# A change to a kernel

A Trainium2 kernel in raw Bass. Each change is traced through the code before it is run; then its result is given, and at the end why.

## The inputs

From the reference program:

~~~python
D_MODEL = 1024
BATCH = 1
SEQ = 1024
DEPTH = 1
DEC_BATCH = 8
DEC_SEQ = 1
PAST_LEN = 8192
PAGE_SIZE = 128
EPS = 1e-6
Q_BLOCK = 128
MLA_HEADS = 8
MLA_NOPE = 64
MLA_ROPE = 32
MLA_V = 64
Q_LORA = 256
KV_LORA = 128
ROPE_BASE = 10000.0
MLA_SCALE = (MLA_NOPE + MLA_ROPE) ** -0.5
DSA_HEADS = 8
DSA_HEAD_DIM = 64
DSA_SCALE = DSA_HEAD_DIM ** -0.5
IDX_HEADS = 8
IDX_DIM = 64
IDX_TOPK_MAX = 256
REL_BUCKETS = 32
REL_MAX_DIST = 128
N_EXPERTS = 64
TOP_K = 6
N_GROUPS = 8
TOPK_GROUPS = 4
D_EXPERT = 256
D_SHARED = 256
ROUTED_SCALE = 2.5
EXPERT_BLOCK = 128
MLA_OUT = MLA_HEADS * MLA_V
DSA_OUT = DSA_HEADS * DSA_HEAD_DIM
MIX_WIDTH = MLA_OUT + DSA_OUT
IN_SIZES = (Q_LORA, KV_LORA, MLA_ROPE, DSA_OUT, DSA_OUT, DSA_OUT, IDX_HEADS * IDX_DIM, IDX_DIM, IDX_HEADS)
D_IN = Q_LORA + KV_LORA + MLA_ROPE + 3 * DSA_OUT + IDX_HEADS * IDX_DIM + IDX_DIM + IDX_HEADS
kernel_name = 'hymba_mla_dsa_moe_adaln_step'
~~~

## The kernel

This version passes the check below. Parts that the changes do not touch are left out, as marked.

~~~python
import math
from contextlib import ExitStack
import numpy as np
import concourse.bass as bass
from concourse import mybir
F32 = mybir.dt.float32
I32 = mybir.dt.int32
U32 = mybir.dt.uint32
BF16 = mybir.dt.bfloat16
ALU = mybir.AluOpType
ACT = mybir.ActivationFunctionType
AX = mybir.AxisListType
RMAX = bass.bass_isa.ReduceOp.max
P = 128
D = 1024
KD = D // P
SEQ, NS, PAST, PAGE = 1024, 8, 8192, 128
NT = SEQ // P
NTOK = SEQ + NS
NPG = PAST // PAGE
EPS = 1e-6
H, NOPE, ROPE, VD = 8, 64, 32, 64
# ... lines 23 to 25 left out
DSA_SCALE = 64 ** -0.5
TOPK = 256
NB_REL = 32
NE, TK, NG, TKG, DE = 64, 6, 8, 4, 256
# ... lines 30 to 36 left out
NQ = -(-(NE + (NTOK * TK - NE) // GRP) // 4)
NQ += NQ % 2
NBLK = 2 * NQ
# ... lines 40 to 46 left out
def shape_constants():
# ... lines 48 to 62 left out
    c["fresh_neg"] = np.where(i % 64 == 63, 0.0, NEG)
    bucket = np.array([t5_bucket(255 - y) for y in range(384)])
    c["rel_onehot"] = (bucket[None, :] == i)
    thr = [min(x for x in range(0, 200) if t5_bucket(x) >= k) for k in range(1, NB_REL)]
# ... lines 67 to 80 stand in the diff
            ep[p, s, 2 * s + p // 8] = 1.0
    c["to_pair"] = ep.reshape(P, NS // 2 * NS)
    c["seq_of"] = (np.minimum(i // 8, 8) == np.arange(NS)[None, :])
    row = np.arange(P)
# ... lines 85 to 112 left out
def build(nc, T):
    root = ExitStack()
    with root:
        sem_cache = {}
        def sem(name):
            if name not in sem_cache:
                sem_cache[name] = nc.alloc_semaphore(name)
            return sem_cache[name]
        stage_name = [""]
        def alloc(ctx):
            def sb(name, shape, dt=F32):
                return ctx.enter_context(nc.sbuf_tensor(stage_name[0] + name, shape, dt))
            def ps(name, dt=F32):
                return ctx.enter_context(nc.psum_tensor(stage_name[0] + name, [P, 512], dt))
            return sb, ps
        sb, _ = alloc(root)
        K = sb("K", [P, CONST.shape[1]])
        G = {"K": K, "c": lambda k: K[:, CONST_AT[k][0]:CONST_AT[k][0] + CONST_AT[k][1]]}
# ... lines 131 to 136 left out
        G["loads"] = sb("loads", [1, 4 * NQ], I32)
        G["nblk"] = sb("nblk", [1, 2], I32)
        G["list"] = sb("list", [P, NBLK], I32)
        G["pages"] = sb("pages", [P, NS // 2], I32)
# ... lines 141 to 146 stand in the diff
            if st is stage_ada:
                weights_in = root.enter_context(ExitStack())
# ... lines 149 to 152 left out
            with ExitStack() as ctx:
                st(nc, T, G, sem, *alloc(ctx))
# ... lines 155 to 157 left out
            nc.clear_and_free_semaphores(list(sem_cache.values()))
            nc.all_engine_barrier()
            sem_cache.clear()
def serial(eng, s):
    n = [0]
    def link(ins):
        n[0] += 1
        ins.then_inc(s, 1)
        eng.wait_ge(s, n[0])
    return link
def stage_ada(nc, T, G, sem, sb, ps):
    K, c = G["K"], G["c"]
    NB3 = 6 * D // 2048
    NW = 3
    cs = sb("cs", [NC9, D])
    sc = sb("sc", [NC9, D])
# ... lines 174 to 181 left out
    s_k, s_c, s_w, s_b = sem("ada_const"), sem("ada_c"), [sem(f"ada_w{i}") for i in range(NW)], sem("ada_b")
    s_sc, s_cT, s_cTs, s_mm, s_mod, s_out, s_z = (sem("ada_" + n) for n in ("silu", "cT", "cTs", "mm", "mod", "out", "z"))
    s_tr, s_gt, s_v = sem("ada_tr"), sem("ada_gt"), sem("ada_v")
# ... lines 185 to 209 left out
        def _(act):
            act.wait_ge(s_c, 64)
            act.activation(sc[:, :], cs[:, :], ACT.Sigmoid).then_inc(s_sc, 1)
            act.wait_ge(s_w[(KD - 1) % NW], 16 * ((KD - 1) // NW + 1))
            for (a, b), s in zip(in_cols(), G["s_win"]):
                act.dma_start(G["Win"][:, :, a:b], T["w_in"][0, :, a:b].rearrange("(k p) n -> p k n", p=P)).then_inc(s, 16)
# ... lines 216 to 264 left out
def tiles():
    return [(t, P if t < NT else NS) for t in range(NT + 1)]
def token_rows(prompt, sample, t):
    return prompt[t * P:(t + 1) * P, :] if t < NT else sample
def stage_in(nc, T, G, sem, sb, ps):
    c = G["c"]
    NTT = NT + 1
    order = [0, 1, 2, 3, NT, 4, 5, 6, 7]
    R_ = [P if i < NT else NS for i in order]
# ... lines 274 to 279 left out
    st, epst = sb("st", [P, 4, NTT]), sb("epst", [P, 1])
# ... lines 281 to 296 left out
    pq, pk, pv = [ps("mq0"), ps("mq1")], ps("mk"), ps("mv")
    pA = pv
    cols = in_cols()
    s_ss, s_rs, s_xn, s_t, s_h, s_p, s_e, s_eps, s_b, s_w2, s_v = (
        sem("in_" + n) for n in ("ss", "rstd", "xn", "t", "h", "p", "evac", "eps", "b", "weights", "v"))
    s_x, s_wc, s_cs = sem("in_x"), G["s_win"], [sem("in_cs0"), sem("in_cs1")]
    s_o, s_qT, s_ckT, s_q, s_root, s_rooted, s_rows, s_tT, s_te, s_rd, s_vc = (
        sem("mx_" + n) for n in ("o", "qT", "ckT", "q", "root", "rooted", "rows", "tT", "te", "stored", "vm"))
# ... lines 305 to 534 left out
            def link(ins):
                go(ins)
                dve.wait_ge(s_v, done[0])
# ... lines 538 to 631 left out
    ctxw, sbw, _ = scoped(nc)
    with ctxw:
        W = sbw("W", [P, U.shape[1]], I32)
        ctx, sb1, ps1 = scoped(nc)
        with ctx:
            prompt_scores(nc, T, G, sem, sb1, ps1, U, W, FIRST, widths, at)
        ctx, sb1, ps1 = scoped(nc)
        with ctx:
            sample_mla(nc, T, G, sem, sb1, ps1, G["pagef"], W, thr, FIRST, widths, at)
    ctx, sb1, ps1 = scoped(nc)
# ... lines 642 to 654 left out
    rb, rb31, vb = sb("rb", [NB_REL, H]), sb("rb31", [NB_REL, H]), sb("vrel", [H, 384])
    pS = [[[ps(f"iS{i}{a}{b}") for b in range(2)] for a in range(2)] for i in range(2)]
    s_k, s_wi, s_q, s_s, s_r, s_a, s_v, s_rel, s_bd, s_bv, s_bo, s_bt = (
        sem("ix_" + n) for n in ("k", "wi", "q", "s", "relu", "acc", "v", "rel", "biasd", "biasv", "biaso", "biast"))
# ... lines 659 to 738 left out
def attend(nc, T, G, sem, sb, ps, U, thr, FIRST, widths, at):
    c = G["c"]
    bias = sb("bias", [P, H, 2 * P])
# ... lines 742 to 745 left out
    qd = [sb(f"qdt{i}", [P, 4, P]) for i in range(2)]
    open_row = sb("open_row", [P, SEQ])
    mb = [sb(f"mb{i}", [P, H, 2 * P]) for i in range(2)]
    S = [[sb(f"S{i}{a}", [P, SEQ]) for a in range(2)] for i in range(2)]
# ... lines 750 to 752 left out
    mx, sm, rs = sb("mx", [P, 2, 2]), sb("sm", [P, 2, 2]), sb("rs", [P, 2, 2])
    mxp = sb("mxp", [P, 2, 2, 4])
    eq, rank, ones = sb("eq", [P, SEQ]), sb("rank", [P, SEQ]), sb("onecol", [P, 1])
# ... lines 756 to 758 left out
    pO = [ps("aO0"), ps("aO1")]
    names = ("S", "nm", "P", "T", "evd", "eva", "O", "on", "row", "mb", "rs", "mx", "v", "fin", "bi")
    s_S, s_nm, s_P, s_T, s_evd, s_eva, s_O, s_on, s_row, s_mb, s_rs, s_mx, s_v, s_fin, s_bi = (sem("at_" + n) for n in names)
    s_q, s_out = [sem("at_q0"), sem("at_q1")], [sem("at_o0"), sem("at_o1")]
    pieces = [(0, 1), (1, 2), (2, 4), (4, 8)]
    s_kv, s_vv = ([sem(f"at_{n}{x}") for x in range(len(pieces))] for n in ("k", "v"))
# ... lines 765 to 782 left out
    with nc.Block() as block:
# ... lines 784 to 925 left out
        def _(dve):
# ... lines 927 to 975 left out
            def norm(n):
# ... lines 977 to 981 left out
                dve.tensor_tensor(O[i % 2][:, 4 * g + p, :], pO[n % 2][:, 0:P], RB[n % 2][:, :], ALU.mult).then_inc(s_on, 1)
# ... lines 983 to 995 left out
def scoped(nc):
    ctx = ExitStack()
    def sb(name, shape, dt=F32):
        return ctx.enter_context(nc.sbuf_tensor(name, shape, dt))
    def ps(name, w=512):
# ... lines 1001 to 1016 stand in the diff
    NG = NP2 * NQ
# ... lines 1018 to 1030 left out
    s_pg, s_q, s_idx, s_qt, s_qb, s_T, s_evd, s_eva, s_S, s_R, s_v, s_z, s_wx, s_wc, s_ws, s_sd = (
        sem("di_" + n) for n in ("pg", "q", "idx", "qt", "qb", "T", "evd", "eva", "S", "R", "v", "z", "wx", "wc", "ws", "sd"))
    s_k = [sem(f"di_k{i}") for i in range(NKI)]
    idx_rows = T["cache_idx_k"][0].rearrange("n (j s) d -> (n j) (s d)", j=NQ)
    fresh = T["o11"].rearrange("l b s d -> (l b s) d")
    with nc.Block() as block:
        @block.sync
        def _(sp):
            sp.dma_start(pages[:, :], T["page_table"].rearrange("(a b) p -> (b p) a", b=2), allow_slow_non_contiguous=True).then_inc(s_pg, 16)
            qi = T["p"][SEQ:NTOK, C_QI:C_QI + 512].rearrange("b (h d) -> b h d", h=H)
            for a in range(2):
                sp.dma_start(qr[:, :, a, :], qi).then_inc(s_q, 16)
            sp.dma_start(wf[:, :], T["wi"][SEQ:NTOK, :]).then_inc(s_q, 16)
            sp.dma_start(fk[:, :], fresh).then_inc(s_q, 16)
        @block.gpsimd
        def _(pool):
            pool.wait_ge(s_idx, 1)
            for g in range(NG):
                if g >= NKI:
                    pool.wait_ge(s_T, 4 * (g - NKI + 1))
                if g >= 4:
                    pool.wait_ge(s_k[(g - 4) % NKI], 16 * ((g - 4) // NKI + 1))
                pool.indirect_dma_start(out=KI[g % NKI][:, :, :].rearrange("p s d -> p (s d)"), out_offset=None, in_=idx_rows,
                                        in_offset=bass.IndirectOffsetOnAxis(ap=idx[:, g // NQ, g % NQ:g % NQ + 1], axis=0)).then_inc(s_k[g % NKI], 16)
# ... lines 1055 to 1170 left out
def sample_mla(nc, T, G, sem, sb, ps, pagef, W, thr, FIRST, widths, at):
# ... lines 1172 to 1177 left out
    NKR = 4
    KC = [sb(f"KC{i}", [P, 16, ROPE]) for i in range(NKR)]
    KF = [sb(f"KF{i}", [P, ROPE]) for i in range(2)]
    LT = [sb(f"LT{i}", [P, 512]) for i in range(3)]
# ... lines 1182 to 1200 left out
    tmp, orow = SQ_[0:64, 0, :], SQ_[0:NS, 1, :]
# ... lines 1202 to 1205 left out
    pO, pF, pD, pC = pN[:, 256:384], pN[:, 384:400], pN[:, 400:416], pN[:, 416:416 + NP2]
# ... lines 1207 to 1210 left out
     s_S, s_fin, s_mx, s_am, s_M, s_ex, s_pv, s_on, s_o2, s_tm, s_g, s_rr, s_ot, s_nc, s_or) = (sem("dm_" + n) for n in names)
    s_l = [sem(f"dm_l{j}") for j in range(8)]
    s_kr, s_f = [sem(f"dm_kr{j}") for j in range(NKR)], [sem("dm_f0"), sem("dm_f1")]
    NSEL = NT - FIRST
    SD = G["SD"]
# ... lines 1216 to 1218 left out
    ujunk, sjunk, wide = sb("ujunk", [P, SEQ], BF16), sb("sjunk", [P, NSL], BF16), sb("wide", [P, SEQ])
# ... lines 1220 to 1223 left out
    s_ct, s_nb, s_cv, s_sc, s_zr, s_zd = (sem("dm_" + n) for n in ("ct", "nb", "cv", "sc", "zr", "zd"))
# ... lines 1225 to 1266 left out
    with nc.Block() as block:
# ... lines 1268 to 1486 left out
        def _(dve):
# ... lines 1488 to 1638 left out
            for u, (pr, ch, k, cnt) in enumerate(uses):
                cg = 9 * pr + ch
                if k >= 0:
                    n = slots_in(cg)
                    for a in range(cnt):
# ... lines 1644 to 1646 left out
                        if kn in picks:
                            uses_ = tau // 3 + 1
                            lo = (n - 1) - tau
                            src = pK[kn % 3][:, 256 + base(tau):256 + base(tau) + 16 * uses_].rearrange("p (s w) -> p s w", w=16)
                            dve.tensor_copy(numc[cg % 2][:, lo:n:3, :], src).then_inc(s_nc, 1)
                        dve.tensor_reduce(ssqc[cg % 2][:, n - 1 - tau, :], SQ[kn % 4].rearrange("p (h d) -> p h d", h=H),
                                          AX.X, ALU.add).then_inc(s_red, 1)
# ... lines 1654 to 1667 left out
                    u_join()
            dve.wait_ge(s_o2, 1)
# ... lines 1670 to 1676 stand in the diff
    junk = sb("zj", [P, NP2, NSL], BF16)
    thr = G["thr"]
    cnt, need, pre = (sb("z" + n, [P, NP2]) for n in ("cnt", "need", "pre"))
    eq, rank, ones = sb("zeq", [P, NP2, NSL]), sb("zrank", [P, NP2, NSL]), sb("zones", [P, NSL])
# ... lines 1681 to 1684 left out
    key, row = sb("zkey", [P, NSL]), sb("zrow", [P, NSL])
    lst = sb("zlst", [32, NP2, 32])
# ... lines 1687 to 1693 stand in the diff
            def total(n, w):
                pe.wait_ge(s_c, n + 1)
                pe.matmul(pC[:, 0:NP2], c(w), cnt[:, :], start=True, stop=True).then_inc(s_p, 1)
# ... lines 1697 to 1699 left out
            for pr in range(NP2):
                pe.wait_ge(s_ab, pr + 1)
# ... lines 1702 to 1704 left out
                m.then_inc(s_l, 1)
            pe.wait_ge(s_i, 32)
            pe.transpose(pG[:, 0:16], ld[0][:, :], c("ident")[0:16, 0:16])
# ... lines 1708 to 1726 stand in the diff
            def count(op, by):
                for pr in range(NP2):
                    x = by if isinstance(by, float) else by[:, pr:pr + 1]
                    link(dve.tensor_scalar(junk[:, pr, :], SD[:, pr, :], x, 0.0, op, ALU.add, accum_out=cnt[:, pr:pr + 1]))
            link(dve.memset(ones[:, :], 1.0))
            count(ALU.is_gt, thr)
            dve.sem_inc(s_c, 1)
            dve.wait_ge(s_p, 1)
# ... lines 1735 to 1739 left out
            dve.sem_inc(s_c, 1)
            dve.wait_ge(s_p, 2)
# ... lines 1742 to 1764 left out
            for pr in range(NP2):
# ... lines 1766 to 1769 left out
                if pr >= 2:
                    dve.wait_ge(s_l, pr - 1)
# ... lines 1772 to 1779 left out
                dve.sem_inc(s_ab, 1)
            dve.wait_ge(s_l, NP2)
            dve.tensor_copy(lst[:, :, :].rearrange("p a b -> p (a b)"), pL[0:32, 0:NP2 * 32]).then_inc(s_lc, 1)
            dve.wait_ge(s_t, 1)
# ... lines 1784 to 1897 stand in the diff
    Wo = sb("Wo", [P, KD, D])
    Wr = sb("Wr", [P, KD, NE])
    mod = {n: (sb("r_" + n, [P, D]), sb("rs_" + n, [NS, D])) for n in ("ga", "sf", "cf")}
    gf = sb("gfr", [P, D])
    mi = sb("mi", [NS, D])
    xi = [sb(f"xi{i}", [P, D]) for i in range(2)]
    x1 = G["z"]
    h2 = [sb(f"h2{i}", [P, D]) for i in range(2)]
    mT = [sb(f"mT{i}", [P, KD, P]) for i in range(2)]
# ... lines 1907 to 1912 stand in the diff
    s_in, s_xi, s_st = [sem("ou_i0"), sem("ou_i1")], [sem("ou_xi0"), sem("ou_xi1")], [sem("ou_s0"), sem("ou_s1")]
    s_w = [sem("ou_w0"), sem("ou_w1")]
    xp, xs = T["x_prompt"][0], T["x_sample"].rearrange("b s d -> (b s) d")
    with nc.Block() as block:
        @block.sync
        def _(sp):
            def constants():
                for j, n in ((2, "ga"), (3, "sf"), (4, "cf")):
                    sp.dma_start(mod[n][0][:, :], T["mod"][NS:NC9, j * D:(j + 1) * D].to_broadcast([P, D])).then_inc(s_m, 16)
# ... lines 1922 to 1957 stand in the diff
            def out(t, R):
                if t < NT:
                    pe.wait_ge(s_in[t % 2], 16 * (t // 2 + 1))
                else:
                    pe.wait_ge(s_mte, 1)
                if t:
                    pe.wait_ge(s_x1, 2 * t)
                for n in range(2):
                    if t == 0:
                        pe.wait_ge(s_w[n], 16)
                    for k in range(KD):
                        m = pe.matmul(pY[n][0:R, :], mT[t % 2][:, k, 0:R], Wo[:, k, n * 512:(n + 1) * 512], start=(k == 0), stop=(k == KD - 1))
                    m.then_inc(s_y, 1)
            def route(t, R):
                pe.wait_ge(s_h, t + 1)
# ... lines 1973 to 1979 left out
                if t:
                    pe.wait_ge(s_lg, t)
# ... lines 1982 to 1991 stand in the diff
        @block.scalar
        def _(act):
            def mt():
                act.wait_ge(s_mt, 1)
# ... lines 1996 to 2001 stand in the diff
                        act.wait_ge(s_r, t)
                    act.activation(hT[:, 4 * n:4 * n + 4, 0:R], pT[n][:, :].rearrange("p (k r) -> p k r", k=4)[:, :, 0:R], ACT.Copy).then_inc(s_hte, 1)
            act.wait_ge(s_z, 1)
            for t, R in tiles():
# ... lines 2006 to 2011 left out
                    act.wait_ge(s_ss, t)
# ... lines 2013 to 2025 stand in the diff
                link(dve.scalar_tensor_tensor(out=A[a][0:R, :], in0=A[a][0:R, :], scalar=1.0, in1=gf[0:R, :], op0=ALU.add, op1=ALU.mult))
            for t, R in tiles():
                a = 0 if t < NT else 1
                if t >= 2:
                    dve.wait_ge(s_st[t % 2], 16 * (t // 2))
                    dve.wait_ge(s_ht, 2 * (t - 1))
                if t == NT:
                    link(dve.memset(h2[t % 2][:, :], 0.0))
# ... lines 2034 to 2039 stand in the diff
                if t:
                    dve.wait_ge(s_r, t)
                    dve.tensor_copy(lg[0:P, t - 1, :], pR[0:P, 0:NE]).then_inc(s_lg, 1)
                dve.wait_ge(s_rt, t + 1)
                link(dve.reciprocal(st[0:R, 2, t:t + 1], st[0:R, 1, t:t + 1]))
# ... lines 2045 to 2050 stand in the diff
    c, lg = G["c"], G["lg"]
    NTT = NT + 1
    sh = [P, NTT, NE]
    SC, BI, S1, S2, SEL, GT, SV = (sb("g" + n, sh) for n in ("SC", "BI", "S1", "S2", "SEL", "GT", "SV"))
    br, ones, tot, car, pre = sb("gbr", [P, NE]), sb("gone", [P, NE]), sb("gtot", sh), sb("gcar", sh), sb("gpre", sh)
    m1, m2, cn, gr = (sb("g" + n, [P, NTT, NG]) for n in ("m1", "m2", "cn", "gr"))
    pw, pe2 = sb("gpw", [P, NTT, NG, NG]), sb("gpe", [P, NTT, NG, NG])
    top, need, sums = sb("gtop", [P, NTT, 8]), sb("gneed", [P, NTT]), sb("gsum", [P, NTT])
    nb, nbi, be = sb("gnb", [P, NE]), sb("gnbi", [P, NE], I32), sb("gbe", [P, NE])
# ... lines 2060 to 2068 left out
    pB, pD, pE, pL = pZ[:, 0:64], pZ[:, 64:128], pZ[:, 128:256], pZ[:, 256:256 + NBLK]
    WG, WD = sb("hWG", [P, KD, 2 * DE]), sb("hWD", [P, 2, D])
    X, Y = [sb(f"hX{i}", [P, D]) for i in range(2)], [sb(f"hY{i}", [P, D]) for i in range(2)]
# ... lines 2072 to 2079 left out
    s_in, s_v, s_sg, s_sel, s_cnt, s_eb, s_AB, s_lt, s_m = (sem("gd_" + n) for n in names)
# ... lines 2081 to 2339 left out
        def _(sp):
            for v in range(4):
                sp.dma_start(G["loads"][0:1, v * NQ:(v + 1) * NQ], G["expert"][v:v + 1, 0:NQ]).then_inc(s_m, 16)
            sp.dma_start(G["nblk"][0:1, 0:1], G["expert"][4:5, 0:1]).then_inc(s_m, 16)
            sp.wait_ge(s_m, 80)
# ... lines 2345 to 2349 left out
    X = [sb(f"{pre}X{i}", [P, D]) for i in range(4)]
# ... lines 2351 to 2358 left out
    s_ix, s_xt, s_xe, s_gu, s_sg, s_a1, s_a, s_at, s_ate, s_y, s_ye, s_k = (sem(pre + n) for n in names)
    s_w, s_wd, s_x = ([sem(f"{pre}{n}{i}") for i in range(4)] for n in ("w", "wd", "x"))
    s_st = [sem(f"{pre}st{i}") for i in range(2)]
# ... lines 2362 to 2371 left out
        def _(sp):
            def weights(i, j):
                load = [sp.value_load(G["loads"][0:1, bass.ds(i * 2 + (v * NQ + j), 1)], min_val=0, max_val=2 * NE - 1) for v in range(4)]
                for v in range(4):
                    sp.wait_ge(s_gu, i * 4 + (2 * j + v // 2 + 3))
                    sp.dma_start(WG[v][:, :, :], T["w_e_gu"][0, bass.ds(load[v] % NE, 1)].rearrange("a (k p) n -> p (a k) n", p=P),
                                 cond=load[v] >= NE, bounds_check="skip_entire_dma").then_inc(s_w[v], 16)
                for v in range(4):
                    sp.wait_ge(s_y, i * 8 + (4 * j + 2 * (v // 2) + 5))
                    sp.dma_start(WD[v][:, :, :], T["w_e_down"][0, bass.ds(load[v] % NE, 1)].rearrange("a (k p) n -> p (a k) n", p=P),
                                 cond=load[v] >= NE, bounds_check="skip_entire_dma").then_inc(s_wd[v], 16)
            run(sp, weights)
        @block.gpsimd
        def _(pool):
            def gather(i, q):
                for u in range(2):
                    b = 2 * q + u
                    pool.wait_ge(s_xt, (i * 4 + b) * 2 + 1)
                    pool.tensor_copy(ix[b][:, :], G["list"][:, bass.ds(i * 4 + b, 1)]).then_inc(s_ix, 1)
                    pool.wait_ge(s_ix, i * 4 + b + 1)
                    pool.sem_inc(s_k, 1)
                    pool.indirect_dma_start(out=X[b][:, :], out_offset=None, in_=T["h2"],
                                            in_offset=bass.IndirectOffsetOnAxis(ap=ix[b][:, 0:1], axis=0)).then_inc(s_x[b], 16)
            run(pool, gather)
# ... lines 2396 to 2507 left out
        def _(sp):
            pairs = sp.value_load(G["nblk"][0:1, 0:1], min_val=1, max_val=NQ)
            for u in range(2):
                sp.wait_ge(s_st[u], pairs * 16 + 16)
            sp.sem_inc(s_z, 1)
# ... lines 2513 to 2522 left out
    s_m, s_v, s_w, s_p, s_t, s_a, s_z, s_o = (sem("cb_" + n) for n in ("m", "v", "w", "p", "t", "a", "z", "o"))
# ... lines 2524 to 2527 left out
        def _(sp):
            sp.dma_start(gf[:, :], T["mod"][NS:NC9, 5 * D:6 * D].to_broadcast([P, D])).then_inc(s_m, 16)
            sp.dma_start(gfs[:, :], T["mod"][0:NS, 5 * D:6 * D]).then_inc(s_m, 16)
            for t, R in tiles():
                sp.wait_ge(s_z, t + 1)
                sp.dma_start(token_rows(y_p, y_s, t), z[0:R, t, :]).then_inc(s_o, 16)
            sp.wait_ge(s_o, 16 * (NT + 1))
        @block.gpsimd
        def _(pool):
            for t, R in tiles():
                if t >= NE_:
                    pool.wait_ge(s_p, t - NE_ + 1)
                    pool.wait_ge(s_a, t - NE_ + 1)
                for k in list(range(NV, TK)) + list(range(NV)):
                    pool.indirect_dma_start(out=E[t % NE_][0:R, k, :], out_offset=None, in_=T["yblk"],
                                            in_offset=bass.IndirectOffsetOnAxis(ap=G["slot"][0:R, t, k:k + 1], axis=0)
                                            ).then_inc((s_ev if k < NV else s_ep)[t % NE_], 16)
        @block.scalar
        def _(act):
            for t, R in tiles():
                if t >= 2:
                    act.wait_ge(s_p, t - 1)
                for k in range(NV, TK):
                    a = act.activation(W[t % 2][0:R, k - NV, 0:R], c("ident")[0:R, 0:R], ACT.Copy, scale=G["gate"][0:R, t, k:k + 1])
                a.then_inc(s_w, 1)
        @block.tensor
        def _(pe):
            for t, R in tiles():
                pe.wait_ge(s_w, t + 1)
                pe.wait_ge(s_ep[t % NE_], 16 * (TK - NV) * (t // NE_ + 1))
                if t >= 2:
                    pe.wait_ge(s_t, t - 1)
                for n in range(2):
                    for k in range(NV, TK):
                        m = pe.matmul(pS[t % 2][n][0:R, :], W[t % 2][0:R, k - NV, 0:R], E[t % NE_][0:R, k, n * 512:(n + 1) * 512],
                                      start=(k == NV), stop=(k == TK - 1))
                m.then_inc(s_p, 1)
# ... lines 2565 to 2598 left out
    arrays, T = {}, {}
# ... lines 2600 to 2602 left out
        T[name] = nc.dram_tensor(f"in_{name}", a.shape, mybir.dt.from_np(a.dtype), kind="ExternalInput").ap()
# ... lines 2604 to 2608 left out
        T[name] = nc.dram_tensor(f"s_{name}", shape, F32).ap()
# ... lines 2610 to 2614 left out
~~~

## The check

Each version is built for the chip and then run in the instruction-level simulator with its race detector on. The run must end, and the outputs must be finite and agree with the reference within bounds. A version can fail by a data race, a semaphore race, a deadlock, NaN or inf, wrong values, a read of memory that it has not written, or a refusal by the build. The simulator fills memory that was never written with NaN and refuses most reads of bytes that still belong to an earlier tile.

## Change 1, to the kernel above

~~~diff
--- before.py
+++ after.py
@@ -67,14 +67,16 @@
     c["rel_from"] = np.array(thr)[None, :] + np.zeros((P, 1))
     c["row8"] = np.where(i == NS, 1.0, 0.0) + np.zeros((1, P))
     hb = np.zeros((P, H, 64))
-    for p in range(64):
+    for p in range(P):
         hb[p, p % 8] = 1.0
     c["own_head"] = hb.reshape(P, 512)
-    es = np.zeros((P, NS, NS))
-    for p in range(16):
-        for s in range(NS):
-            es[p, s, s] = p < 8
-    c["to_row"] = es.reshape(P, NS * NS)
+    es = np.zeros((P, 2, NS))
+    for p in range(P):
+        for s in range(2):
+            es[p, s, 4 * s + p // 32] = p % 32 < 8
+    c["to_row"] = es.reshape(P, 2 * NS)
+    c["col7"] = np.zeros((P, 15))
+    c["col7"][:, 7] = 1.0
     ep = np.zeros((P, NS // 2, NS))
     for p in range(16):
         for s in range(NS // 2):
@@ -141,6 +143,7 @@
         G["pagef"] = sb("pagef", [P, NS // 2])
         G["SD"] = sb("SD", [P, NS // 2, PAGE + 1])
         G["thr"] = sb("sthr", [P, NS // 2])
+        G["gpos"], G["grow"] = sb("gpos", [P, 16]), sb("grow", [P, 16], I32)
         for st in (stage_ada, stage_in, stage_index, stage_prompt, stage_sample, stage_out, stage_dispatch, stage_routed,
                    stage_combine):
             stage_name[0] = st.__name__[6:] + "_"
@@ -1001,16 +1004,7 @@
         return ctx.enter_context(nc.psum_tensor(name, [P, w], F32))
     return ctx, sb, ps
 def stage_sample(nc, T, G, sem, sb, ps):
-    pagef, SD = G["pagef"], G["SD"]
-    gpos, grow = sb("gpos", [P, 16]), sb("grow", [P, 16], I32)
-    qb, kb, vb = sb("qb", [P, NS, 512]), sb("kb", [P, NS, 512]), sb("vb", [P, NS, 512])
-    rel = sb("rel", [P, NB_REL, H])
-    ctx, sb1, ps1 = scoped(nc)
-    with ctx:
-        sample_select(nc, T, G, sem, sb1, ps1, pagef, SD, gpos, grow, qb, kb, vb, rel)
-    ctx, sb1, ps1 = scoped(nc)
-    with ctx:
-        sample_dsa(nc, T, G, sem, sb1, ps1, gpos, grow, qb, kb, vb, rel)
+    sample_select(nc, T, G, sem, sb, ps, G["pagef"], G["SD"], G["gpos"], G["grow"])
 def stage_index(nc, T, G, sem, sb, ps):
     c, pages, pagef, SD = G["c"], G["pages"], G["pagef"], G["SD"]
     NP2, NQ, NKI = NS // 2, 4, 8
@@ -1670,7 +1664,7 @@
             dve.tensor_tensor(tmp, pK[0][0:64, 0:512], c("own_head")[0:64, :], ALU.mult).then_inc(s_tm, 1)
             dve.wait_ge(s_o2, 2)
             dve.tensor_copy(orow, pK[1][0:NS, 0:512]).then_inc(s_or, 1)
-def sample_select(nc, T, G, sem, sb, ps, pagef, SD, gpos, grow, qb, kb, vb, rel):
+def sample_select(nc, T, G, sem, sb, ps, pagef, SD, gpos, grow):
     c = G["c"]
     NP2, NSL = NS // 2, PAGE + 1
     NPOOL = T["cache_idx_k"].shape[1]
@@ -1687,7 +1681,7 @@
     ld = [sb("zld0", [16, P]), sb("zld1", [16, P])]
     gr = sb("zgr", [P, 16])
     pC, pL, pG = ps("zC"), ps("zL"), ps("zG")
-    s_b, s_v, s_c, s_p, s_ab, s_l, s_lc, s_o, s_i, s_t = (sem("dz_" + n) for n in ("b", "v", "c", "p", "ab", "l", "lc", "o", "i", "t"))
+    s_v, s_c, s_p, s_ab, s_l, s_lc, s_o, s_i, s_t = (sem("dz_" + n) for n in ("v", "c", "p", "ab", "l", "lc", "o", "i", "t"))
     with nc.Block() as block:
         @block.tensor
         def _(pe):
@@ -1708,19 +1702,12 @@
             pe.transpose(pG[:, 16:32], ld[1][:, :], c("ident")[0:16, 0:16]).then_inc(s_t, 1)
         @block.sync
         def _(sp):
-            kf, vf = T["o9"].rearrange("l b s h d -> (l b s) (h d)"), T["o10"].rearrange("l b s h d -> (l b s) (h d)")
-            for src, dst in ((T["qd"][SEQ:NTOK, :], qb), (kf, kb), (vf, vb)):
-                for b in range(NS):
-                    sp.dma_start(dst[:, b, :], src[b:b + 1, :].to_broadcast([P, 512])).then_inc(s_b, 16)
-            sp.dma_start(rel[:, :, :].rearrange("p k h -> p (k h)"),
-                         T["rel_bias"].rearrange("(o k) h -> o (k h)", o=1).to_broadcast([P, NB_REL * H])).then_inc(s_b, 16)
             sp.wait_ge(s_lc, 1)
             for a, n in enumerate(("dpos", "drow")):
                 sp.dma_start(T[n].rearrange("n a b -> a n b"), lst[:, :, 16 * a:16 * a + 16]).then_inc(s_o, 16)
             sp.wait_ge(s_o, 32)
             for a, n in enumerate(("dpos", "drow")):
                 sp.dma_start(ld[a][:, :], T[n].rearrange("n (s h a) b -> (n s h) (a b)", s=2, h=2)).then_inc(s_i, 16)
-            sp.wait_ge(s_b, 16 * 25)
         @block.vector
         def _(dve):
             link = serial(dve, s_v)
@@ -1784,114 +1771,6 @@
             link(dve.tensor_copy(gpos[:, :], pG[:, 0:16]))
             link(dve.tensor_scalar(gr[:, :], pG[:, 16:32], float(NPOOL * PAGE - 1), None, ALU.min))
             link(dve.tensor_copy(grow[:, :], gr[:, :]))
-def sample_dsa(nc, T, G, sem, sb, ps, gpos, grow, qb, kb, vb, rel):
-    c = G["c"]
-    KS, VS = sb("KS", [P, 16, 512]), sb("VS", [P, 16, 512])
-    rd = sb("rdd", [P, NB_REL - 1, H])
-    M = sb("yM", [P, 16, NB_REL - 1])
-    M2 = sb("yM2", [P, 16, NB_REL - 1])
-    dist, isf, notf = sb("dist", [P, 16]), sb("isf", [P, 16]), sb("notf", [P, 16])
-    S, sf = sb("yS", [P, 16, H]), sb("sf", [P, NS, H])
-    PN, PF = sb("PN", [P, 16, H]), sb("PF", [P, 16, H])
-    mx, mh = sb("ymx", [P, 16, H]), sb("ymh", [P, NS, H])
-    prod = [sb("prod0", [P, 512]), sb("prod1", [P, 512])]
-    tmp = [sb("ytmp0", [H, 512]), sb("ytmp1", [H, 512])]
-    den = sb("yden", [H, NS])
-    orow = sb("yorow", [NS, 512])
-    pO, pD, pR = [ps("yO0"), ps("yO1")], ps("yD"), ps("yR")
-    s_vv, s_v, s_m, s_M, s_p, s_e, s_o, s_n, s_r, s_c, s_st, s_dn = (
-        sem("dy_" + n) for n in ("vv", "v", "m", "M", "p", "e", "o", "n", "r", "c", "st", "dn"))
-    s_k1 = [sem(f"dy_k{j}") for j in range(16)]
-    k_rows = T["cache_dsa_k"][0].rearrange("n s h d -> (n s) (h d)")
-    v_rows = T["cache_dsa_v"][0].rearrange("n s h d -> (n s) (h d)")
-    with nc.Block() as block:
-        @block.sync
-        def _(sp):
-            sp.wait_ge(s_c, 1)
-            sp.dma_start(T["omix"][SEQ:NTOK, 512:1024], orow[:, :]).then_inc(s_st, 16)
-            sp.wait_ge(s_st, 16)
-        @block.gpsimd
-        def _(pool):
-            for j in range(16):
-                pool.indirect_dma_start(out=KS[:, j, :], out_offset=None, in_=k_rows,
-                                        in_offset=bass.IndirectOffsetOnAxis(ap=grow[:, j:j + 1], axis=0)).then_inc(s_k1[j], 16)
-            for j in range(16):
-                pool.indirect_dma_start(out=VS[:, j, :], out_offset=None, in_=v_rows,
-                                        in_offset=bass.IndirectOffsetOnAxis(ap=grow[:, j:j + 1], axis=0)).then_inc(s_vv, 16)
-            pool.wait_ge(s_m, 1)
-            pool.partition_all_reduce(mx[:, :, :].rearrange("p j h -> p (j h)"), S[:, :, :].rearrange("p j h -> p (j h)"), P, RMAX).then_inc(s_M, 1)
-        @block.scalar
-        def _(act):
-            act.wait_ge(s_m, 2)
-            act.activation(S[:, :, :], S[:, :, :], ACT.Exp).then_inc(s_e, 1)
-        @block.vector
-        def _(dve):
-            link = serial(dve, s_v)
-            link(dve.tensor_scalar(dist[:, :], gpos[:, :], -1.0, float(PAST), ALU.mult, ALU.add))
-            link(dve.tensor_scalar(isf[:, :], gpos[:, :], float(PAST), None, ALU.is_equal))
-            link(dve.tensor_scalar(notf[:, :], isf[:, :], -1.0, 1.0, ALU.mult, ALU.add))
-            link(dve.tensor_tensor(rd[:, :, :], rel[:, 1:NB_REL, :], rel[:, 0:NB_REL - 1, :], ALU.subtract))
-            n = NB_REL - 1
-            link(dve.tensor_tensor(M[:, :, :], dist[:, :].unsqueeze(2).to_broadcast([P, 16, n]),
-                                   c("rel_from").unsqueeze(1).to_broadcast([P, 16, n]), ALU.is_ge))
-            for h in range(H):
-                link(dve.tensor_tensor(M2[:, :, :], M[:, :, :], rd[:, :, h].unsqueeze(1).to_broadcast([P, 16, n]), ALU.mult))
-                link(dve.tensor_reduce(mx[:, :, h], M2[:, :, :], AX.X, ALU.add))
-            link(dve.tensor_tensor(mx[:, :, :], mx[:, :, :], rel[:, 0, :].unsqueeze(1).to_broadcast([P, 16, H]), ALU.add))
-            for b in range(NS):
-                link(dve.tensor_tensor(prod[0][:, :], kb[:, b, :], qb[:, b, :], ALU.mult))
-                link(dve.tensor_reduce(sf[:, b, :], prod[0][:, :].rearrange("p (h d) -> p h d", h=H), AX.X, ALU.add))
-            for j in range(16):
-                dve.wait_ge(s_k1[j], 16)
-                link(dve.tensor_tensor(prod[j % 2][:, :], KS[:, j, :], qb[:, j // 2, :], ALU.mult))
-                link(dve.tensor_reduce(S[:, j, :], prod[j % 2][:, :].rearrange("p (h d) -> p h d", h=H), AX.X, ALU.add))
-                link(dve.tensor_scalar(S[:, j, :], S[:, j, :], notf[:, j:j + 1], None, ALU.mult))
-                link(dve.scalar_tensor_tensor(out=S[:, j, :], in0=sf[:, j // 2, :], scalar=isf[:, j:j + 1], in1=S[:, j, :],
-                                              op0=ALU.mult, op1=ALU.add))
-            link(dve.scalar_tensor_tensor(out=S[:, :, :], in0=S[:, :, :], scalar=DSA_SCALE, in1=mx[:, :, :], op0=ALU.mult, op1=ALU.add))
-            dve.sem_inc(s_m, 1)
-            dve.wait_ge(s_M, 1)
-            m4 = mx[:, :, :].rearrange("p (b a) h -> p b a h", a=2)
-            link(dve.tensor_tensor(mh[:, :, :], m4[:, :, 0, :], m4[:, :, 1, :], ALU.max))
-            s4 = S[:, :, :].rearrange("p (b a) h -> p b a h", a=2)
-            link(dve.tensor_tensor(s4, s4, mh[:, :, :].unsqueeze(2).to_broadcast([P, NS, 2, H]), ALU.subtract))
-            dve.sem_inc(s_m, 1)
-            dve.wait_ge(s_e, 1)
-            link(dve.tensor_tensor(PN[:, :, :], S[:, :, :], notf[:, :].unsqueeze(2).to_broadcast([P, 16, H]), ALU.mult))
-            link(dve.tensor_tensor(PF[:, :, :], S[:, :, :], isf[:, :].unsqueeze(2).to_broadcast([P, 16, H]), ALU.mult))
-            dve.sem_inc(s_p, 1)
-            dve.wait_ge(s_dn, 1)
-            link(dve.reciprocal(den[:, :], pD[0:H, 0:NS]))
-            for b in range(NS):
-                dve.wait_ge(s_o, b + 1)
-                if b >= 2:
-                    dve.wait_ge(s_r, b - 1)
-                dve.scalar_tensor_tensor(out=tmp[b % 2][:, :], in0=pO[b % 2][0:H, :], scalar=den[:, b:b + 1], in1=c("own_head")[0:H, :],
-                                         op0=ALU.mult, op1=ALU.mult).then_inc(s_n, 1)
-            dve.wait_ge(s_r, NS)
-            dve.tensor_copy(orow[:, :], pR[0:NS, :]).then_inc(s_c, 1)
-        @block.tensor
-        def _(pe):
-            pe.wait_ge(s_p, 1)
-            for b in range(NS):
-                for a in range(2):
-                    m = pe.matmul(pD[0:H, b:b + 1], S[:, 2 * b + a, :], c("ones")[:, 0:1], start=(a == 0), stop=(a == 1))
-            m.then_inc(s_dn, 1)
-            pe.wait_ge(s_vv, 256)
-            def fold(b):
-                pe.wait_ge(s_n, b + 1)
-                pe.matmul(pR[0:NS, :], c("to_row")[0:H, b * NS:(b + 1) * NS], tmp[b % 2][:, :], start=(b == 0), stop=(b == NS - 1)).then_inc(s_r, 1)
-            for b in range(NS):
-                if b >= 2:
-                    pe.wait_ge(s_n, b - 1)
-                for a in range(2):
-                    j = 2 * b + a
-                    pe.matmul(pO[b % 2][0:H, :], PN[:, j, :], VS[:, j, :], start=(a == 0), stop=False)
-                    m = pe.matmul(pO[b % 2][0:H, :], PF[:, j, :], vb[:, b, :], start=False, stop=(a == 1))
-                m.then_inc(s_o, 1)
-                if b:
-                    fold(b - 1)
-            fold(NS - 1)
 TOKP = (NT + 1) * P
 def stage_out(nc, T, G, sem, sb, ps):
     c = G["c"]
@@ -1907,6 +1786,25 @@
     hT = sb("hT", [P, KD, P])
     junk, st, epst = sb("ojunk", [P, D]), sb("ost", [P, 3, NT + 1]), sb("oeps", [P, 1])
     lg = G["lg"]
+    gpos, grow = G["gpos"], G["grow"]
+    KS = [sb(f"yK{i}", [P, 512]) for i in range(4)]
+    VS = [sb(f"yV{i}", [P, 512]) for i in range(8)]
+    qb = [sb(f"yq{i}", [P, 512]) for i in range(4)]
+    q8, k8, v8 = (sb(n, [NS, 512]) for n in ("yq8", "yk8", "yv8"))
+    rel, rd = sb("yrel", [P, NB_REL, H]), sb("yrd", [P, NB_REL - 1, H])
+    M, M2 = (sb(n, [P, 16, NB_REL - 1]) for n in ("yM", "yM2"))
+    isf, notf, dist = (sb("y" + n, [P, 16]) for n in ("isf", "notf", "dist"))
+    S, bias, top, X = sb("yS", [P, 16, H]), sb("ybias", [P, 16, H]), sb("ytop", [P, NS, H]), sb("yX", [P, 16, 2 * H])
+    PN = sb("yPN", [P, 16, 32])
+    sfr, sfd = sb("ysfr", [NS, H]), sb("ysfd", [NS, NS, H])
+    tmp = [sb("ytmp0", [P, 512]), sb("ytmp1", [P, 512])]
+    rden = sb("yrden", [NS, H])
+    pO, pF = ps("yO"), ps("yF")
+    s_y8, s_rel, s_q, s_k, s_vg = sem("dy_rows"), sem("dy_rel"), [sem(f"dy_q{i}") for i in range(4)], [sem(f"dy_k{j}") for j in range(16)], [sem("dy_v0"), sem("dy_v1")]
+    s_sf, s_sfp, s_sj, s_sc, s_top, s_sub, s_exp, s_p, s_pv, s_tmp, s_den, s_fold, s_mid = (
+        sem("dy_" + n) for n in ("sf", "sfp", "sj", "sc", "top", "sub", "exp", "p", "pv", "tmp", "den", "fold", "mid"))
+    k_rows = T["cache_dsa_k"][0].rearrange("n s h d -> (n s) (h d)")
+    v_rows = T["cache_dsa_v"][0].rearrange("n s h d -> (n s) (h d)")
     pT, pM, pY, pR = [ps(f"oT{i}") for i in range(2)], ps("oM"), [ps("oY0"), ps("oY1")], ps("oR")
     names = ("m", "mt", "mte", "y", "x1", "ss", "rt", "h", "ht", "hte", "r", "lg", "v", "z", "mi")
     s_m, s_mt, s_mte, s_y, s_x1, s_ss, s_rt, s_h, s_ht, s_hte, s_r, s_lg, s_v, s_z, s_mi = (sem("ou_" + n) for n in names)
@@ -1922,36 +1820,66 @@
                     sp.dma_start(mod[n][1][:, :], T["mod"][0:NS, j * D:(j + 1) * D]).then_inc(s_m, 16)
                 sp.dma_start(gf[:, :], T["g_ffn_norm"].to_broadcast([P, D])).then_inc(s_m, 16)
                 sp.dma_start(Wr[:, :, :], T["w_router"][0].rearrange("(k p) n -> p k n", p=P)).then_inc(s_m, 16)
+            def query(b):
+                if b >= 4:
+                    sp.wait_ge(s_sj, 2 * (b - 4) + 2)
+                sp.dma_start(qb[b % 4][:, :], T["qd"][SEQ + b:SEQ + b + 1, :].to_broadcast([P, 512])).then_inc(s_q[b % 4], 16)
+            def fresh_rows():
+                sp.dma_start(rel[:, :, :].rearrange("p k h -> p (k h)"),
+                             T["rel_bias"].rearrange("(o k) h -> o (k h)", o=1).to_broadcast([P, NB_REL * H])).then_inc(s_rel, 16)
+                sp.dma_start(q8[:, :], T["qd"][SEQ:NTOK, :]).then_inc(s_y8, 16)
+                sp.dma_start(k8[:, :], T["o9"].rearrange("l b s h d -> (l b s) (h d)")).then_inc(s_y8, 16)
+                sp.dma_start(v8[:, :], T["o10"].rearrange("l b s h d -> (l b s) (h d)")).then_inc(s_y8, 16)
             for t, R in tiles():
                 if t >= 2 and t < NT:
                     sp.wait_ge(s_y, 2 * (t - 1))
                 if t < NT:
                     sp.dma_start(mT[t % 2][:, :, :], T["mixT"][:, t * P:(t + 1) * P].rearrange("(k p) s -> p k s", p=P)).then_inc(s_in[t % 2], 16)
                 if t == 0:
-                    sp.dma_start(mi[:, :], T["omix"][SEQ:NTOK, :]).then_inc(s_mi, 16)
+                    fresh_rows()
+                    sp.dma_start(mi[:, 0:512], T["omix"][SEQ:NTOK, 0:512]).then_inc(s_mi, 16)
                     for n in range(2):
                         sp.dma_start(Wo[:, :, n * 512:(n + 1) * 512], T["w_out"][0, :, n * 512:(n + 1) * 512]
                                      .rearrange("(k p) n -> p k n", p=P)).then_inc(s_w[n], 16)
                 if t >= 2:
                     sp.wait_ge(s_x1, 2 * (t - 1))
                 sp.dma_start(xi[t % 2][0:R, :], token_rows(xp, xs, t)).then_inc(s_xi[t % 2], 16)
-                if t == 1:
+                if t == 0:
+                    query(0)
+                elif t == 1:
                     constants()
+                    for b in range(1, 4):
+                        query(b)
+                elif t in (2, 3):
+                    query(2 * t)
+                    query(2 * t + 1)
         @block.gpsimd
         def _(pool):
-            for t, R in tiles():
-                pool.wait_ge(s_h, t + 1)
-                if t == NT:
-                    R2 = P
-                else:
-                    R2 = R
-                pool.dma_start(T["h2"][t * P:t * P + R2, :], h2[t % 2][0:R2, :]).then_inc(s_st[t % 2], 16)
-            pool.wait_ge(s_st[0], 16 * 5)
-            pool.wait_ge(s_st[1], 16 * 4)
+            def key(j):
+                if j >= 4:
+                    pool.wait_ge(s_sj, j - 3)
+                pool.indirect_dma_start(out=KS[j % 4][:, :], out_offset=None, in_=k_rows,
+                                        in_offset=bass.IndirectOffsetOnAxis(ap=grow[:, j:j + 1], axis=0)).then_inc(s_k[j], 16)
+            def value(j):
+                pool.indirect_dma_start(out=VS[j % 8][:, :], out_offset=None, in_=v_rows,
+                                        in_offset=bass.IndirectOffsetOnAxis(ap=grow[:, j:j + 1], axis=0)).then_inc(s_vg[j // 8], 16)
+            for j in range(4):
+                key(j)
+            pool.wait_ge(s_w[1], 16)
+            for j in range(8):
+                value(j)
+            for j in range(4, 16):
+                key(j)
+            pool.wait_ge(s_sc, 1)
+            pool.partition_all_reduce(bias[:, :, :].rearrange("p j h -> p (j h)"), S[:, :, :].rearrange("p j h -> p (j h)"), P, RMAX).then_inc(s_top, 1)
+            pool.wait_ge(s_pv, 1)
+            for j in range(8, 16):
+                value(j)
         @block.tensor
         def _(pe):
             def turn_sample():
                 pe.wait_ge(s_mi, 16)
+                pe.wait_ge(s_mid, 1)
                 for k in range(KD):
                     m = pe.transpose(pM[:, k * NS:(k + 1) * NS], mi[:, k * P:(k + 1) * P], c("ident")[0:NS, 0:NS])
                 m.then_inc(s_mt, 1)
@@ -1982,10 +1910,40 @@
                 for k in range(KD):
                     m = pe.matmul(pR[0:R, 0:NE], hT[:, k, 0:R], Wr[:, k, :], start=(k == 0), stop=(k == KD - 1))
                 m.then_inc(s_r, 1)
+            def fresh_scores():
+                pe.wait_ge(s_sf, 1)
+                pe.matmul(pM[:, 64:128], c("ones")[0:NS, :], sfd[:, :, :].rearrange("b s h -> b (s h)"), start=True, stop=True).then_inc(s_sfp, 1)
+            def values(i):
+                if i == 0:
+                    pe.wait_ge(s_p, 1)
+                    for j in range(16):
+                        m = pe.matmul(pM[0:NS, 128:128 + 2 * H], c("col7")[:, 7 - j // 2:15 - j // 2], X[:, j, :], start=(j == 0), stop=(j == 15))
+                    m.then_inc(s_den, 1)
+                else:
+                    pe.wait_ge(s_tmp, 1)
+                pe.wait_ge(s_vg[i], 128)
+                for a in range(2):
+                    for g in range(4):
+                        j = 2 * (4 * i + g) + a
+                        m = pe.matmul(pO[32 * g:32 * g + 32, :], PN[:, j, :], VS[j % 8][:, :], start=(a == 0), stop=(a == 1))
+                m.then_inc(s_pv, 1)
+            def fold():
+                pe.wait_ge(s_tmp, 2)
+                for i in range(2):
+                    m = pe.matmul(pF[0:NS, :], c("to_row")[:, i * NS:(i + 1) * NS], tmp[i][:, :], start=(i == 0), stop=(i == 1))
+                m.then_inc(s_fold, 1)
             for t, R in tiles():
+                out(t, R)
                 if t == 1:
+                    fresh_scores()
+                if t == 4:
+                    values(0)
+                if t == 5:
+                    values(1)
+                if t == 6:
+                    fold()
+                if t == 7:
                     turn_sample()
-                out(t, R)
                 if t:
                     route(*tiles()[t - 1])
             route(*tiles()[NT])
@@ -1996,6 +1954,9 @@
                 act.wait_ge(s_y, 2 * (NT - 1))
                 act.activation(mT[NT % 2][:, :, 0:NS], pM[:, 0:KD * NS].rearrange("p (k r) -> p k r", k=KD), ACT.Copy).then_inc(s_mte, 1)
             def ht(t, R):
+                act.wait_ge(s_h, t + 1)
+                R2 = P if t == NT else R
+                act.dma_start(T["h2"][t * P:t * P + R2, :], h2[t % 2][0:R2, :]).then_inc(s_st[t % 2], 16)
                 for n in range(2):
                     act.wait_ge(s_ht, 2 * t + n + 1)
                     if t:
@@ -2013,13 +1974,78 @@
                 act.activation(junk[0:R, :], x1[0:R, t, :], ACT.Square, accum_out=st[0:R, 0, t:t + 1]).then_inc(s_ss, 1)
                 act.wait_ge(s_ss, t + 1)
                 act.activation(st[0:R, 1, t:t + 1], st[0:R, 0, t:t + 1], ACT.Sqrt, scale=1.0 / D, bias=epst[0:R, 0:1]).then_inc(s_rt, 1)
+                if t == 3:
+                    act.wait_ge(s_sub, 1)
+                    act.activation(X[:, :, 0:H], S[:, :, :], ACT.Exp).then_inc(s_exp, 1)
             ht(*tiles()[NT])
+            act.wait_ge(s_st[0], 16 * 5)
+            act.wait_ge(s_st[1], 16 * 4)
         @block.vector
         def _(dve):
             link = serial(dve, s_v)
             link(dve.memset(epst[:, :], EPS))
             dve.sem_inc(s_z, 1)
             link(dve.memset(lg[:, :, :], 0.0))
+            def wide(x):
+                return x[:, :].unsqueeze(2).to_broadcast([P, 16, H])
+            def relative_bias():
+                n = NB_REL - 1
+                link(dve.memset(PN[:, :, :], 0.0))
+                link(dve.tensor_scalar(dist[:, :], gpos[:, :], -1.0, float(PAST), ALU.mult, ALU.add))
+                link(dve.tensor_scalar(isf[:, :], gpos[:, :], float(PAST), None, ALU.is_equal))
+                link(dve.tensor_scalar(notf[:, :], isf[:, :], -1.0, 1.0, ALU.mult, ALU.add))
+                link(dve.tensor_tensor(M[:, :, :], dist[:, :].unsqueeze(2).to_broadcast([P, 16, n]),
+                                       c("rel_from").unsqueeze(1).to_broadcast([P, 16, n]), ALU.is_ge))
+                dve.wait_ge(s_rel, 16)
+                link(dve.tensor_tensor(rd[:, :, :], rel[:, 1:NB_REL, :], rel[:, 0:NB_REL - 1, :], ALU.subtract))
+                for h in range(H):
+                    link(dve.tensor_tensor(M2[:, :, :], M[:, :, :], rd[:, :, h].unsqueeze(1).to_broadcast([P, 16, n]), ALU.mult))
+                    link(dve.tensor_reduce(bias[:, :, h], M2[:, :, :], AX.X, ALU.add))
+                link(dve.tensor_tensor(bias[:, :, :], bias[:, :, :], rel[:, 0, :].unsqueeze(1).to_broadcast([P, 16, H]), ALU.add))
+                dve.wait_ge(s_y8, 48)
+                link(dve.tensor_tensor(q8[:, :], q8[:, :], k8[:, :], ALU.mult))
+                link(dve.tensor_reduce(sfr[:, :], q8[:, :].rearrange("b (h d) -> b h d", h=H), AX.X, ALU.add))
+                dve.tensor_tensor(sfd[:, :, :], sfr[:, :].unsqueeze(1).to_broadcast([NS, NS, H]),
+                                  c("ident")[0:NS, 0:NS].unsqueeze(2).to_broadcast([NS, NS, H]), ALU.mult).then_inc(s_sf, 1)
+            def scores(a, b):
+                for j in range(a, b):
+                    dve.wait_ge(s_k[j], 16)
+                    dve.wait_ge(s_q[j // 2 % 4], 16 * (j // 8 + 1))
+                    link(dve.tensor_tensor(KS[j % 4][:, :], KS[j % 4][:, :], qb[j // 2 % 4][:, :], ALU.mult))
+                    dve.tensor_reduce(S[:, j, :], KS[j % 4][:, :].rearrange("p (h d) -> p h d", h=H), AX.X, ALU.add).then_inc(s_sj, 1)
+            def finish_scores():
+                dve.wait_ge(s_sj, 16)
+                link(dve.tensor_tensor(S[:, :, :], S[:, :, :], wide(notf), ALU.mult))
+                dve.wait_ge(s_sfp, 1)
+                f = pM[:, 64:128].rearrange("p (b h) -> p b h", b=NS).unsqueeze(2).to_broadcast([P, NS, 2, H])
+                link(dve.tensor_tensor(X[:, :, H:2 * H].rearrange("p (b a) h -> p b a h", a=2), f,
+                                       isf[:, :].rearrange("p (b a) -> p b a", a=2).unsqueeze(3).to_broadcast([P, NS, 2, H]), ALU.mult))
+                link(dve.tensor_tensor(S[:, :, :], S[:, :, :], X[:, :, H:2 * H], ALU.add))
+                dve.scalar_tensor_tensor(out=S[:, :, :], in0=S[:, :, :], scalar=DSA_SCALE, in1=bias[:, :, :],
+                                         op0=ALU.mult, op1=ALU.add).then_inc(s_sc, 1)
+            def subtract_top():
+                dve.wait_ge(s_top, 1)
+                m4 = bias[:, :, :].rearrange("p (b a) h -> p b a h", a=2)
+                link(dve.tensor_tensor(top[:, :, :], m4[:, :, 0, :], m4[:, :, 1, :], ALU.max))
+                s4 = S[:, :, :].rearrange("p (b a) h -> p b a h", a=2)
+                dve.tensor_tensor(s4, s4, top[:, :, :].unsqueeze(2).to_broadcast([P, NS, 2, H]), ALU.subtract).then_inc(s_sub, 1)
+            def split():
+                dve.wait_ge(s_exp, 1)
+                link(dve.tensor_tensor(PN[:, :, 0:H], X[:, :, 0:H], wide(notf), ALU.mult))
+                dve.tensor_tensor(X[:, :, H:2 * H], X[:, :, 0:H], wide(isf), ALU.mult).then_inc(s_p, 1)
+            def own(i):
+                dve.wait_ge(s_pv, i + 1)
+                dve.tensor_tensor(tmp[i][:, :], pO[:, :], c("own_head"), ALU.mult).then_inc(s_tmp, 1)
+            def sample_rows():
+                r = lambda x: x.rearrange("b (h d) -> b h d", h=H)
+                dve.wait_ge(s_den, 1)
+                link(dve.reciprocal(rden[:, :], pM[0:NS, 128:128 + H]))
+                link(dve.tensor_tensor(r(v8[:, :]), r(v8[:, :]), pM[0:NS, 128 + H:128 + 2 * H].unsqueeze(2).to_broadcast([NS, H, 64]), ALU.mult))
+                dve.wait_ge(s_fold, 1)
+                link(dve.tensor_tensor(v8[:, :], v8[:, :], pF[0:NS, :], ALU.add))
+                dve.tensor_tensor(r(mi[:, 512:1024]), r(v8[:, :]), rden[:, :].unsqueeze(2).to_broadcast([NS, H, 64]), ALU.mult).then_inc(s_mid, 1)
+            relative_bias()
+            scores(0, 2)
             dve.wait_ge(s_m, 128)
             A = mod["cf"]
             for a, R in ((0, P), (1, NS)):
@@ -2034,6 +2060,11 @@
                 dve.wait_ge(s_xi[t % 2], 16 * (t // 2 + 1))
                 for n in range(2):
                     sl = slice(n * 512, (n + 1) * 512)
+                    if n == 1:
+                        if t < 3:
+                            scores(5 * t + 2, 5 * t + 4)
+                        elif t == 3:
+                            subtract_top()
                     dve.wait_ge(s_y, 2 * t + n + 1)
                     link(dve.tensor_tensor(x1[0:R, t, sl], pY[n][0:R, :], mod["ga"][a][0:R, sl], ALU.mult))
                     dve.tensor_tensor(x1[0:R, t, sl], x1[0:R, t, sl], xi[t % 2][0:R, sl], ALU.add).then_inc(s_x1, 1)
@@ -2045,6 +2076,18 @@
                 link(dve.scalar_tensor_tensor(out=h2[t % 2][0:R, :], in0=x1[0:R, t, :], scalar=st[0:R, 2, t:t + 1], in1=A[a][0:R, :],
                                               op0=ALU.mult, op1=ALU.mult))
                 dve.tensor_tensor(h2[t % 2][0:R, :], h2[t % 2][0:R, :], mod["sf"][a][0:R, :], ALU.add).then_inc(s_h, 1)
+                if t < 3:
+                    scores(5 * t + 4, min(16, 5 * t + 7))
+                if t == 2:
+                    finish_scores()
+                elif t == 3:
+                    split()
+                elif t == 4:
+                    own(0)
+                elif t == 5:
+                    own(1)
+                elif t == 6:
+                    sample_rows()
             dve.wait_ge(s_r, NT + 1)
             dve.tensor_copy(lg[0:NS, NT, :], pR[0:NS, 0:NE]).then_inc(s_lg, 1)
 def stage_dispatch(nc, T, G, sem, sb, ps):
~~~

### Trace

1. Hunks in order.
 - Constants: `own_head` filled for 128 rows, `to_row` reshaped from 64 to 2*NS = 16 columns, `col7` of 15 columns added.
 - Build: `gpos`, `grow` move into `G`.
 - `stage_sample` calls only `sample_select`; the `qb`, `kb`, `vb`, `rel` loads and `s_b` go.
 - `sample_dsa` is deleted.
 - `stage_out` gains KS (4), VS (8), qb (4), row tiles, S, X, PN, tmp, banks `pO`, `pF` and the `dy_` semaphores.
 - SP: adds `query`, `fresh_rows`; `mi` loads only columns 0:512.
 - Pool: the h2 stores go; key and value gathers and the all-reduce come in.
 - PE: `fresh_scores`, `values`, `fold`; `turn_sample` moves from t=1 to t=7.
 - Act: h2 stores inside `ht`, an Exp at t=3.
 - DVE: the attention pieces are spread over the tile loop.

2. Constants. `es[p, s, 4*s + p//32] = p % 32 < 8` maps row 32g+h of half i to output row 4i+g. `own_head` for p=32g+h has p%8 = h, so one head per row. `c("col7")[:, 7-j//2:15-j//2]` is 7:15 for j=0 (the one at index 0), 4:12 for j=6 (index 3), 0:8 for j=15 (index 7), so it selects row j//2. `sample_mla` uses `own_head[0:64]`, which is unchanged. Its fold matrix is left out; only a use of `to_row` there would matter, and none is printed.

3. Removed waits. The final `sp.wait_ge(s_b, 16 * 25)` went together with its 25 loads. `gpos` and `grow` are written by linked DVE copies in `sample_select`, and the stage ends before `stage_out` gathers through them. The DRAM half `omix[.., 512:1024]` is no longer written; does `mi` still read it? `mi[:, 0:512]` from `omix[.., 0:512]` shows not, and `sample_rows` writes `mi[:, 512:1024]`.

4. Space. PSUM: pO, pF, pT two, pM, pY two, pR make eight 2 KiB banks, exactly the eight per partition that the Trainium skill's PSUM page gives. SBUF in bytes: Wo 32768, Wr 2048, mod 24576, gf 4096, mi 4096, xi 8192, h2 8192, mT 8192, hT 4096, junk 4096, small 112, giving 100464. New: KS 8192, VS 16384, qb 8192, q8/k8/v8 6144, rel and rd 2016, M and M2 3968, three masks 192, S and bias 1024, top 256, X 1024, PN 2048, sfr, sfd and rden 320, tmp 4096, giving 53856. With a 36864-byte `z` this is 191184. About 21 KiB remain of 208 KiB for `K` and the other globals. SD, lg and the rest printed take roughly 5 KiB. The width of `K` is not printed in full, so the total cannot be closed; no overflow is shown.

5. Key ring. `key(j)` waits `s_sj >= j-3`: key(4) needs 1, key(15) needs 12. The reduce of j-4 is the last reader of KS[j%4], and it carries that increment, so the reuse is ordered. Does Pool stall? Its order is keys 0..3, `s_w[1]`, values 0..7, keys 4..15. SP issues Wo at t=0 without a wait, so `s_w[1]` arrives. DVE runs scores(0,2) first, raising `s_sj` to 2.

6. Query ring. DVE intervals are 0-2, then t=0: 2-4, 4-7; t=1: 7-9, 9-12; t=2: 12-14, 14-16, sixteen in all. j=8 needs `s_q[0] >= 32`, from query(4) in SP t=2, behind `s_y >= 2`, `s_x1 >= 2` and `s_sj >= 2`. All three are met in DVE t=0. j=12 needs query(6) in SP t=3, behind `s_y >= 4`, `s_x1 >= 4`, `s_sj >= 6`, met by the end of DVE t=1's x1. j=14 needs query(7), `s_sj >= 8`; 12 is reached by then. No cycle. Each `s_q[i]` has its second DMA issued only after DVE consumed the first, so no wait can be met by mixed completions.

7. Fresh scores. `sfd[b,s,h] = sfr[b,h]*ident[b,s]`, and the ones matmul over 8 rows broadcasts row s to all partitions at `pM[:, 64:128]`. PE reaches it at t=1, after out(1); `s_sf` was raised before the DVE loop. `finish_scores` at t=2 waits `s_sfp`. The multiply has one PSUM input, `f`, beside SBUF `isf`, which the VectorE PSUM rule permits, and three free dims, the same rank as the old subtraction. Formula: S*notf + fresh*isf, then scale and bias, equal to the deleted one.

8. Maximum and exponent. `s_sc` (t=2 end) frees Pool's all-reduce, which overwrites `bias` after its DVE reader is complete. `subtract_top` at t=3, n=1 waits `s_top`, and it precedes the second x1 of t=3. Act's Exp sits after t=3's Sqrt, which needs that x1; so `s_sub` is already coming. DVE `split` waits `s_exp` only after `s_h` of t=3. Act's way to Exp depends on `s_sub` and on the earlier ht(2), whose PE partner route(2) runs at PE t=3. No loop. X's low half is written by Act and its high half by DVE; `s_p` follows both.

9. Values. PE t=4: out(4), values(0), route(3). `s_p` comes at the end of DVE t=3, which needs `s_r >= 3` (route(2), PE t=3). DVE t=4 needs `s_r >= 4` (route(3)), after values(0), whose inputs do not depend on DVE t=4. At t=5 values(1) waits `s_tmp >= 1`, from own(0) at the end of DVE t=4, and `s_vg[1] >= 128`. Pool issues those eight gathers after `s_pv >= 1`, which also covers the last readers of VS[0..7]. fold at t=6 needs `s_tmp >= 2` from DVE t=5; turn_sample at t=7 needs `s_mid` from DVE t=6, which needs `s_fold`. Each link points backwards.

10. Bits in `pO`. For a=0 four groups open on partitions 32g..32g+31 and close at a=1. Does one `start` erase another? The Trainium skill's PSUM page clears bits per bank and quadrant, and each group owns one quadrant, so not. PN columns 8..31 are zeroed by the memset, so all 128 rows read by `own` are finite. A start at partition 96 is a column tile the TensorE page lists (0/32/64/96).

11. Bank `pM`. Uses: columns 64:128 (t=1), 128:144 (t=4), 0:64 (t=7). The DVE read at t=2 ends before `s_p`, which gates t=4. The reads in `sample_rows` precede `s_mid`, which gates the transposes. Thus PE never writes while DVE reads the bank. `start` at t=4 clears bits only; nothing accumulates onto the old groups.

12. Sample output. Denominator: X holds exp in 0:8 and exp*isf in 8:16, both summed per sequence. `v8*fresh + pF`, times `rden`, matches the reference algebra. `s_y8 >= 48` was waited in `relative_bias`, covering v8.

13. Act. `mt()` waits `s_mt`, now from PE t=7, which requires `s_mid` and hence Act's Sqrt of t=6. The call site is in omitted lines. Its own `s_y >= 14` means out(6), which needs x1 of t=5; a call before Sqrt of t=6 would hang, while one at t=7 or 8 does not. Nothing printed places it at 6. h2 stores: DVE t=2 waits `s_st[0] >= 16`, the store in ht(0), which precedes route(0)'s evacuation. Final counts of 80 and 64 match five and four stores.

14. Weighing. No fault found in the printed lines. The riskiest new access is reuse of VS by `value(8..15)`, closed by `pool.wait_ge(s_pv, 1)`; next is the move of `turn_sample`, closed by `pe.wait_ge(s_mid, 1)` unless the hidden `mt()` call is early. SBUF total remains the other open item. The forecast is a pass.

Verdict before the run: it passes the check (chance of passing: 82 in 100).

### Result

The version passed the check. It also gave the right result on a Trainium2 chip.

## Why change 1 passed

A near version failed with a semaphore race:

~~~text
SemaphoreRace: DVE (I-19953) waits for semaphore $107 dy_q >= 16, which can be met by SP (I-19211) (incremented it to 16) and also by SP (I-19224) (incremented it to 64): on hardware the wait may pass after either.
~~~

From that version to this one:

~~~diff
--- before.py
+++ after.py
@@ -1801,5 +1801,5 @@
     rden = sb("yrden", [NS, H])
     pO, pF = ps("yO"), ps("yF")
-    s_y8, s_rel, s_q, s_k, s_vg = sem("dy_rows"), sem("dy_rel"), sem("dy_q"), [sem(f"dy_k{j}") for j in range(16)], [sem("dy_v0"), sem("dy_v1")]
+    s_y8, s_rel, s_q, s_k, s_vg = sem("dy_rows"), sem("dy_rel"), [sem(f"dy_q{i}") for i in range(4)], [sem(f"dy_k{j}") for j in range(16)], [sem("dy_v0"), sem("dy_v1")]
     s_sf, s_sfp, s_sj, s_sc, s_top, s_sub, s_exp, s_p, s_pv, s_tmp, s_den, s_fold, s_mid = (
         sem("dy_" + n) for n in ("sf", "sfp", "sj", "sc", "top", "sub", "exp", "p", "pv", "tmp", "den", "fold", "mid"))
@@ -1824,5 +1824,5 @@
                 if b >= 4:
                     sp.wait_ge(s_sj, 2 * (b - 4) + 2)
-                sp.dma_start(qb[b % 4][:, :], T["qd"][SEQ + b:SEQ + b + 1, :].to_broadcast([P, 512])).then_inc(s_q, 16)
+                sp.dma_start(qb[b % 4][:, :], T["qd"][SEQ + b:SEQ + b + 1, :].to_broadcast([P, 512])).then_inc(s_q[b % 4], 16)
             def fresh_rows():
                 sp.dma_start(rel[:, :, :].rearrange("p k h -> p (k h)"),
@@ -2011,5 +2011,5 @@
                 for j in range(a, b):
                     dve.wait_ge(s_k[j], 16)
-                    dve.wait_ge(s_q, 16 * (j // 2 + 1))
+                    dve.wait_ge(s_q[j // 2 % 4], 16 * (j // 8 + 1))
                     link(dve.tensor_tensor(KS[j % 4][:, :], KS[j % 4][:, :], qb[j // 2 % 4][:, :], ALU.mult))
                     dve.tensor_reduce(S[:, j, :], KS[j % 4][:, :].rearrange("p (h d) -> p h d", h=H), AX.X, ALU.add).then_inc(s_sj, 1)
~~~

The place most easily broken is the `qb` ring. SP issues `query(0)` at t=0 and `query(1)` to `query(3)` at t=1 with no wait among them, so four broadcasts can be in flight together. The near version counted all of them on one `s_q`. The message names the wait `dy_q >= 16`, met by the SP increment to 16 and also by one to 64. The 64 is the fourth increment of 16, so likely `query(3)`. A wait of 16 then does not show that `qb[0]` has landed.

The passing code gives each slot a semaphore: `then_inc(s_q[b % 4], 16)`, waited with `16 * (j // 8 + 1)`. The second DMA of a slot comes only after `sp.wait_ge(s_sj, 2 * (b - 4) + 2)`: `query(4)` needs `s_sj >= 2`, that is, the reduce of j=1, after DVE has passed the first wait on `s_q[0]`. So one DMA per semaphore is in flight.

The deciding rule is in the message and in the Trainium skill's DMA page, which asks for one semaphore per in-flight slot because engines finish independently. The near version was not run on a chip as far as shown.

The trace in hindsight. The forecast was right. Step 6 decided it: "its second DMA issued only after DVE consumed the first" is the line of reasoning the near version lacks, though step 14 ranked VS reuse as riskier. Step 4 rested on the unprinted width of `K`, step 13 on the unprinted call of `mt()`. The pass settles that the space suffices and that the call does not hang.

To carry over. When several DMAs for a ring of buffers can be in flight at once and are waited for one at a time, check that each slot in flight has its own semaphore and that a semaphore's next DMA is issued only after the consumer has passed the wait for the previous one, or after the previous one has completed.
